# A change to a kernel

A Trainium2 kernel in raw Bass. Each change is traced through the code before it is run; then its result is given, and at the end why.

## The inputs

From the reference program:

~~~python
D_MODEL = 1024
BATCH = 1
SEQ = 512
DEPTH = 1
D_MIX = D_MODEL
ATTN_WIDTH = D_MIX // 2
SSM_WIDTH = D_MIX - ATTN_WIDTH
QK_NOPE_DIM = 128
QK_ROPE_DIM = 64
V_HEAD_DIM = 128
N_ATTN_HEADS = ATTN_WIDTH // V_HEAD_DIM
Q_RANK = D_MODEL // 4
KV_RANK = D_MODEL // 8
ROPE_THETA = 10000.0
Q_BLOCK = 128
SSM_GROUP_CH = 16
SSM_GROUPS = SSM_WIDTH // SSM_GROUP_CH
SSM_STATE = 64
DT_MIN = 1e-3
DT_MAX = 1e-1
EPS = 1e-6
SPLITS = (Q_RANK, KV_RANK, QK_ROPE_DIM, ATTN_WIDTH, SSM_WIDTH, SSM_WIDTH)
D_IN = sum(SPLITS)
DEPTH_2 = 2
HEAD_DIM = 64
N_NSA_HEADS = 8
N_NSA_KV = 2
NSA_GROUP = N_NSA_HEADS // N_NSA_KV
N_FOX_HEADS = 8
MIX_WIDTH = (N_NSA_HEADS + N_FOX_HEADS) * HEAD_DIM
N_BRANCH = 3
CMP_LEN = 32
CMP_STRIDE = 16
CMP_HIDDEN = 256
SEL_BLOCK = 64
SEL_TOPK = 16
WINDOW = 512
SEL_Q_BLOCK = 32
ROPE_THETA_2 = 500000.0
ROPE_DIMS = HEAD_DIM // 4
D_FF = 4 * D_MODEL
NORM_EPS = 1e-6
NEG_INF = -1e30
FORCED_SCORE = 1e4
NSA_Q_COLS = N_NSA_HEADS * HEAD_DIM
def setup_inputs(seed=0):
    out = dict(first_inputs(seed))
    for name, value in second_inputs(seed + 1).items():
        if name != "x":
            out[name + "_2"] = value
    return out
def setup_inputs(seed=0):
    import zlib
    import numpy as np
    out = dict(_drawn_inputs(seed))
    spreads = {}
    factors = {'s5_lam_re': 200.0,
     'b_glu': 8.0,
     'b_nsa_gate_2': 36.326,
     'cmp_pos_k_2': 8.0,
     'cmp_b1_k_2': 64.0,
     'cmp_b2_k_2': 200.0,
     'cmp_b1_v_2': 8.0,
     'cmp_b2_v_2': 6.528,
     's5_lam_im': 24.896,
     's5_log_dt': 26.168,
     's5_b_re': 34.376,
     's5_b_im': 34.432,
     's5_c_re': 34.008,
     's5_c_im': 34.472}
    for name, (base, spread) in spreads.items():
        noise = np.random.default_rng([zlib.crc32(name.encode()), seed]).standard_normal(out[name].shape)
        drawn = base * np.exp(spread * noise) if base else spread * noise
        out[name] = __import__('jax').numpy.asarray(drawn.astype(out[name].dtype))
    for name, factor in factors.items():
        out[name] = (out[name] * factor).astype(out[name].dtype)
    return out
~~~

## The kernel

This version passes the check below. Parts that the changes do not touch are left out, as marked.

~~~python
# ... lines 1 to 5 stand in the diff
F32 = mybir.dt.float32
I32 = mybir.dt.int32
ALU = mybir.AluOpType
ACT = mybir.ActivationFunctionType
AX_X = mybir.AxisListType.X
P = 128
SEQ = 512
# ... lines 13 to 19 left out
G, CH, ST = 32, 16, 64
L = 8
NC = SEQ // L
NQ, GQ = 4, 8
# ... lines 24 to 58 left out
def constants():
# ... lines 60 to 69 left out
    col = np.zeros((P, 8), np.float32)
    col[:, 0] = np.tile(inv1, 4)
    col[:, 1] = np.tile(np.repeat([-1.0, 1.0], 32), 2)
    col[:, 2] = np.repeat([-1.0, 1.0], ST)
    return {
        "c_ident": np.eye(P, dtype=np.float32), "c_tri": tri, "c_cmask": cmask.reshape(P, T * 32),
        "c_valid": valid, "c_cos2": c2, "c_sin2": s2, "c_col": col,
# ... lines 77 to 82 stand in the diff
    "pos_in bglu_in angle trig rope_tab rope_ps rope_done "
    "bc_in cT_ps cT b_bar m1 m1T_ps w1T m3 tap_ps taps toep st_ps st_sb turn_ps turned state y_ps y_sb yT_ps yp "
# ... lines 85 to 94 left out
DG = 2 * G
DQ = 2 * GQ
NK = L + 1
def one_units(a, unit, colblock, quad, t_blocks, sem):
# ... lines 99 to 106 left out
    pieces = []
    for k in range(2):
        pieces.append((("q", k * 768, H1, NOPE), w[k, :, :, 0:NOPE]))
        pieces.append((("q", k * 768 + 512, H1, ROPE1), w[k, :, :, NOPE:NOPE + ROPE1]))
    unit("uq", 4, pieces, sem.rq_ps, 2)
# ... lines 112 to 114 left out
def build(nc, a, out, first=True, second=True):
# ... lines 116 to 124 left out
        "mixT_ps mixT_act mixT_dve up_ps relu relu_sq down "
        "act_chain dve_chain pool_chain out_done").split()
# ... lines 127 to 133 stand in the diff
            return ctx.enter_context(nc.sbuf_tensor(name, [parts, *free], F32))
        ps = [ctx.enter_context(nc.psum_tensor(f"ps{b}", [P, 512], F32)) for b in range(8)]
# ... lines 136 to 138 left out
        ident, swap2 = sb("ident", P), sb("swap2", P)
# ... lines 140 to 155 left out
        BIGW = 28672
        BIG = sb("BIG", BIGW)
        def carve(at, *shape):
            n = int(np.prod(shape))
            assert at + n <= BIGW, (at, n)
            v = BIG[:, at:at + n]
# ... lines 162 to 187 left out
        R_NORM, R_B1, R_POS, R_B2K, R_BF = 19, 51, 59, 123, 125
        def t_blocks(w, n):
# ... lines 190 to 196 stand in the diff
            unit(name, 4, pieces, sema, value)
        if first:
            one_units(a, unit, colblock, quad, t_blocks, sem)
        B1 = int(first)
        if second:
            for l in range(DEPTH):
                w = a["w_in_2"][l]
                at = 0
                pieces = []
                for c, n in ((C_VS, P), (C_VW, P), (C_GATE, NGATE), (C_FF, 8)):
                    pieces.append(((at, n), t_blocks(w, (c, c + n))))
                    at += n
                pj = lambda n: NPJ * l + n + 1
                quad(f"n1_{l}", pieces, sem.proj, pj(3))
# ... lines 211 to 232 left out
        by_name, at, owner, loads = {}, 0, [None] * NS, [0] * NS
        for u in units:
# ... lines 235 to 241 stand in the diff
                owner[s] = u
            loads[u.slot] += 16 * len(u.pieces)
            u.landed = loads[u.slot]
            by_name[u.name] = u
            at += u.slots
        def slots(u):
            return WR[:, u.slot:u.slot + u.slots, :].rearrange("p s n -> p (s n)")
        def arrived(pe, name):
            u = by_name[name]
            pe.wait_ge(wring[u.slot], u.landed)
            return slots(u)
        def block_of(name, pe, width=P):
            return arrived(pe, name).rearrange("p (k c) -> p k c", c=width)
        def norm_squares(act, v, x_count):
            for t in range(T):
                act.wait_ge(*x_count(t))
                if v or t:
                    act.wait_ge(sem.sq, T * v + t)
                if v and t == 0:
                    act.wait_ge(sem.rstd, T * v)
                nc.scalar.activation(junk if v + V0 else BIG[:, 6144:6144 + D], X[:, t, :], ACT.Square, accum_out=ss[:, t:t + 1]).then_inc(sem.sq, 1)
        def norm_rstd(pool, v):
            for t in range(T):
# ... lines 265 to 267 left out
                pool_link(nc.gpsimd.tensor_scalar(ms[:, t:t + 1], ss[:, t:t + 1], 1.0 / D, EPS, ALU.mult, ALU.add))
# ... lines 269 to 274 left out
        def norm_transpose(pe, v, t):
            pe.wait_ge(sem.xn, T * v + t + 1)
            for half in range(2):
# ... lines 278 to 280 left out
                for k in range(4):
                    last = nc.tensor.transpose(ps[i % 4][:, P * k:P * k + P],
                                               xn[:, t % 2, 512 * half + P * k:512 * half + P * k + P], ident[:])
                last.then_inc(sem.xT, 1)
        def norm_evacuate(dve, v, t, chunked):
            g0 = R_PRE1 if chunked else R_NORM + 8 * (v + V0 - 1)
            for half in range(2):
# ... lines 288 to 290 left out
                if chunked:
# ... lines 292 to 295 left out
                else:
                    last = nc.vector.tensor_tensor(
                        HT[:, 4 * half:4 * half + 4, P * t:P * t + P],
                        ps[i % 4][:].rearrange("p (k n) -> p k n", k=4),
                        gain[:, :, None].to_broadcast([P, 4, P]), ALU.mult)
                last.then_inc(sem.hT, 1)
        def norm_dve(dve, v, chunked=False):
            norm_scale(dve, v, 0)
            norm_scale(dve, v, 1)
            for t in range(T):
                norm_evacuate(dve, v, t, chunked)
                if t + 2 < T:
                    norm_scale(dve, v, t + 2)
# ... lines 309 to 318 left out
        def post_factor(pool, w, tile_half):
            last_e = {tile_half(e)[0]: e for e in range(8)}
            for t in range(T):
# ... lines 322 to 324 left out
                pool_link(nc.gpsimd.tensor_tensor(pms[:, t:t + 1], pss[:, t, 0:1], pss[:, t, 1:2], ALU.add))
                pool_link(nc.gpsimd.tensor_scalar(pms[:, t:t + 1], pms[:, t:t + 1], 1.0 / D, EPS, ALU.mult, ALU.add))
                nc.gpsimd.tensor_tensor(prstd[:, t:t + 1], pms[:, t:t + 1], neghalf[:, 0:1], ALU.pow)\
                    .then_inc(sem.post_rstd, 1)
        def post_add(dve, w, tile_half):
            dve.wait_ge(sem.postgain_in, 16 * (w + 1))
            last_e = {tile_half(e)[0]: e for e in range(8)}
            def add(t):
                dve.wait_ge(sem.post_rstd, T * w + t + 1)
                dve.wait_ge(sem.post_y, 8 * w + last_e[t] + 1)
                nc.vector.scalar_tensor_tensor(X[:, t, :], Y[:, t, :], prstd[:, t:t + 1], X[:, t, :],
                                               ALU.mult, ALU.add).then_inc(sem.x_new, 1)
            waiting = []
            for e in range(8):
# ... lines 339 to 342 left out
                if e == last_e[t]:
                    waiting.append(t)
                if len(waiting) > 1:
                    add(waiting.pop(0))
            for t in waiting:
                add(t)
# ... lines 349 to 359 left out
        def dve_link(ins, eng=nc.vector):
            chains["dve"] += 1
            ins.then_inc(sem.dve_chain, 1)
            eng.wait_ge(sem.dve_chain, chains["dve"])
# ... lines 364 to 371 left out
        if first:
# ... lines 373 to 376 left out
            UT = carve(9216, G, NC)
            W1 = carve(11264, DQ, P)
# ... lines 379 to 385 stand in the diff
            SA, SV = carve(21888, DQ, NC), carve(22912, DQ, NC)
            B1_, B2_ = carve(23936, DQ, CH), carve(24192, DQ, CH)
            BB, BW = carve(24448, DQ, CH), carve(24704, DQ, CH)
            C1_, C2_ = carve(24960, 2, P), carve(25216, 2, P)
# ... lines 390 to 399 stand in the diff
            DK = BIG[0:CH, 28400:28528].rearrange("p (g n) -> p g n", g=GQ)
            DECAY = BIG[:, 28528:28592]
            zss, zms, zrs = BIG[:, 28592:28594], BIG[:, 28594:28596], BIG[:, 28596:28604].rearrange("p (t n) -> p t n", n=2)
            QN, KN = carve(8192, H1, SEQ), carve(10240, H1, SEQ)
            QR, V1 = carve(12288, 2, SEQ), carve(13312, T, WIDE)
            COS1, SIN1 = BIG[:, 15360:15872], BIG[:, 15872:16384]
# ... lines 406 to 408 left out
            GTMP, BGLU = carve(24576, 2, WIDE), BIG[:, 25600:26112]
            ANG, ROT = carve(26112, 2, SEQ), carve(27136, 2, SEQ)
# ... lines 411 to 417 stand in the diff
        def one_small():
            return [(col[:], a["c_col"]), (swap1[:], a["c_swap1"]), (turn[:], a["c_turn"])]
        def one_params_dma(act):
# ... lines 421 to 424 left out
            act.dma_start(LDT, a["s5_log_dt"].rearrange("a d g -> a (d g)").to_broadcast([P, DG])).then_inc(sem.par_in, 16)
            act.dma_start(DROW, a["s5_d"][0].rearrange("(g h) -> g h", h=CH)).then_inc(sem.par_in, 16)
        def one_bc_dma(act, q):
            if q:
                act.wait_ge(sem.b_bar, q)
                act.wait_ge(sem.cT_ps, q)
            gs_ = slice(GQ * q, GQ * q + GQ)
            for d in range(2):
                re, im = (a[n][0, d, gs_].rearrange("g p h -> p g h") for n in ("s5_b_re", "s5_b_im"))
                for dst, parts in ((B1_, (re, im)), (B2_, (im, re))):
                    for o in range(2):
                        act.dma_start(dst[ST * o:ST * o + ST, GQ * d:GQ * d + GQ, :], parts[o]).then_inc(sem.bc_in, 16)
                re, im = (a[n][0, d, gs_].rearrange("g h p -> (g h) p") for n in ("s5_c_re", "s5_c_im"))
                for order, parts in enumerate(((re, im), (im, re))):
                    for o in range(2):
                        act.dma_start(CN[:, 2 * order + d, ST * o:ST * o + ST], parts[o]).then_inc(sem.bc_in, 16)
        N_BC = 16 * 2 * 8
        def one_pe(pe):
            pe.wait_ge(sem.par_in, 16 * 6)
            for i in range(2):
                nc.tensor.transpose(ps[6][:, DG * i:DG * i + DG], LAM[:, i, :], ident[0:DG, 0:DG])
            nc.tensor.transpose(ps[6][0:CH, P:P + G], DROW, ident[0:G, 0:G]).then_inc(sem.par_ps, 1)
# ... lines 447 to 460 left out
            pe.wait_ge(sem.par, 1)
            for b in range(4):
                for g in range(8):
                    last = nc.tensor.transpose(ps[4 + b][:, NC * g:NC * g + NC], U8[:, 8 * b + g, :], ident[0:NC, 0:NC])
# ... lines 465 to 468 left out
            for m in range(T):
# ... lines 470 to 472 left out
                for k in range(4):
                    last = nc.tensor.transpose(ps[4 + m][:, P * k:P * k + P], ZN[:, m % 2, P * k:P * k + P], ident[:])
# ... lines 475 to 506 stand in the diff
                    lo = ps[4 + b][0:CH, P * j:P * j + P]
                    nc.tensor.matmul(lo, BB[:, GQ + g, :], M3[:, GQ + g, CH:NK * CH], start=True, stop=True)
                    nc.tensor.matmul(lo[:, P - CH:P], BB[:, g, :], M3[:, g, 0:CH], start=False, stop=True,
                                     skip_group_check=True)
# ... lines 511 to 536 stand in the diff
                last = nc.tensor.matmul(y[:, 0:NC - 1], M3[:, GQ + g, 0:L * CH], SV[:, GQ + g, 0:NC - 1][:, ::-1],
# ... lines 538 to 544 stand in the diff
                    last = nc.tensor.transpose(ps[4 + b][0:NC, P * j:P * j + P], YS[:, NC * g:NC * g + NC], ident[:])
                last.then_inc(sem.yT_ps, 1)
        def glu_pe(pe):
            pe.wait_ge(sem.ge, 1)
            pe.wait_ge(sem.yp, 2 * NQ)
            pe.wait_ge(sem.y_sb, NQ)
            pe.wait_ge(sem.turned, 4 * NQ)
            for m in range(T):
                for k in range(4):
                    last = nc.tensor.transpose(ps[m][:, P * k:P * k + P], YG[:, m, P * k:P * k + P], ident[:])
# ... lines 555 to 561 left out
        def latent_pe(pe):
            wq = arrived(pe, "uq")
# ... lines 564 to 594 left out
        def attention_pe(pe):
# ... lines 596 to 600 left out
            for u in range(NU1 + 4):
                if u < NU1:
# ... lines 603 to 605 left out
                    tok = slice(P * m, P * m + P)
# ... lines 607 to 611 left out
                if 0 <= w < NU1:
# ... lines 613 to 615 left out
                    for b in range(T):
                        last = nc.tensor.transpose(ps[3 + w % 2][:, P * b:P * b + P], PR1[:, w % 2, P * b:P * b + P], ident[:])
# ... lines 618 to 644 left out
        TT2 = nc.vector.tensor_tensor
        TS = nc.vector.tensor_scalar
        def reduce_angle(x, t1, t2):
            dve_link(TS(t1, x, 1.0 / TWO_PI, ROUND, ALU.mult, ALU.add))
            dve_link(TS(t1, t1, ROUND, None, ALU.subtract))
            for part in (PI2_A, PI2_B, PI2_C):
                dve_link(nc.vector.scalar_tensor_tensor(x, t1, -part, x, ALU.mult, ALU.add))
            dve_link(TS(t1, x, PI_SAFE, -PI_SAFE, ALU.min, ALU.max))
            dve_link(TS(t2, t1, -1.0, None, ALU.mult))
            dve_link(TT2(t2, t2, t1, ALU.max))
            return TS(t2, t2, -1.0, float(np.float32(np.pi / 2)), ALU.mult, ALU.add)
        def cmul(out_c, out_s, ac, as_, bc, bs, t1, t2):
# ... lines 657 to 661 left out
            dve_link(TT2(out_s, out_s, t2, ALU.add))
        def one_params(dve):
            LR, LI, TH, ER, SN, CS_, DEN, T1, T2 = (PA[:, i, :] for i in range(9))
            UC, US, EA = PA[:, 9:18, :], PA[:, 18:27, :], PA[:, 27:36, :]
            dve.wait_ge(sem.par_ps, 1)
            TS(LR, ps[6][:, 0:DG], -1e-4, None, ALU.min)
            nc.vector.tensor_copy(LI, ps[6][:, DG:2 * DG])
            dve_link(nc.vector.tensor_copy(DT_, ps[6][0:CH, P:P + G]))
# ... lines 670 to 677 left out
            dve_link(TS(T1, T1, 1.0, None, ALU.subtract))
# ... lines 679 to 682 left out
            dve_link(TT2(CRE, CRE, T2, ALU.add))
# ... lines 684 to 686 left out
            dve_link(TT2(DEN, DEN, T1, ALU.add))
# ... lines 688 to 690 left out
            dve_link(TS(CIM, CIM, col[:, 2:3], None, ALU.mult))
# ... lines 692 to 696 left out
            while n < L:
                b = lambda v: v[:, n:n + 1, :].to_broadcast([P, n, DG])
                t1, t2 = TMP[:, 0:n * DG].rearrange("p (n g) -> p n g", g=DG), TMP[:, 512:512 + n * DG].rearrange("p (n g) -> p n g", g=DG)
# ... lines 700 to 706 left out
            for n in range(5):
                c, s = WP[:, 0, n, :], WP[:, 1, n, :]
                cmul(WP[:, 0, n + 1, :], WP[:, 1, n + 1, :], c, s, c, s, TMP[:, 0:DG], TMP[:, DG:2 * DG])
            nc.vector.tensor_copy(T1, T1).then_inc(sem.par, 1)
            dve.wait_ge(sem.par, 1)
        def by_group(v, q, d):
            return v[:, :, G * d + GQ * q:G * d + GQ * q + GQ].rearrange("p k g -> p g k")
        def s5_prepare(dve, q):
            def pg(v, width):
                w = v.rearrange("p (d g) -> p d g", d=2)[:, :, GQ * q:GQ * q + GQ]
                return w[:, :, :, None].to_broadcast([P, 2, GQ, width])
            four = lambda v: v.rearrange("p (d g) n -> p d g n", d=2)
            if q:
                dve.wait_ge(sem.state, 3 * q)
            nc.vector.memset(CC[:, :, 0:1], 1.0)
            dve_link(nc.vector.memset(SS_[:, :, 0:1], 0.0))
            for s in range(6):
                n = 2 ** s
                t = TMP[:, 0:DQ * n].rearrange("p (d g n) -> p d g n", d=2, n=n)
                t2 = four(SA)[:, :, :, 0:n]
# ... lines 727 to 730 left out
            if q:
                dve.wait_ge(sem.tap_ps, 2 * q)
# ... lines 733 to 737 left out
            dve_link(TT2(t2, pg(CIM, CH), four(B1_), ALU.mult))
            TT2(four(BB), four(BB), t, ALU.add)
# ... lines 740 to 746 stand in the diff
                t = TMP[:, 0:GQ * P].rearrange("p (g k n) -> p g k n", g=GQ, n=CH)
                ar = by_group(AR, q, d)[:, :, step][:, :, :, None].to_broadcast([P, GQ, L, CH])
                ai = by_group(AI, q, d)[:, :, step][:, :, :, None].to_broadcast([P, GQ, L, CH])
                bb = BB[:, GQ * d:GQ * d + GQ, None, :].to_broadcast([P, GQ, L, CH])
                bw = BW[:, GQ * d:GQ * d + GQ, None, :].to_broadcast([P, GQ, L, CH])
                TT2(m, ar, bb, ALU.mult)
                dve_link(TT2(t, ai, bw, ALU.mult))
                last = nc.vector.scalar_tensor_tensor(
                    M1[:, GQ * d:GQ * d + GQ, :].rearrange("p g n -> p (g n)"), TMP[:, 0:GQ * P], col[:, 2:3],
                    M1[:, GQ * d:GQ * d + GQ, :].rearrange("p g n -> p (g n)"), ALU.mult, ALU.add)
                if d == 0:
# ... lines 758 to 770 stand in the diff
                ar = by_group(AR, q, d)[:, :, step][:, :, :, None].to_broadcast([P, GQ, NK, CH])
                ai = by_group(AI, q, d)[:, :, step][:, :, :, None].to_broadcast([P, GQ, NK, CH])
                c1 = C1_[:, d, :].rearrange("p (g n) -> p g n", g=GQ)[:, :, None, :].to_broadcast([P, GQ, NK, CH])
                c2 = C2_[:, d, :].rearrange("p (g n) -> p g n", g=GQ)[:, :, None, :].to_broadcast([P, GQ, NK, CH])
                TT2(m, ar, c1, ALU.mult)
                dve_link(TT2(t, ai, c2, ALU.mult))
                last = TT2(m, m, t, ALU.add)
                if d == 0:
                    dve_link(last)
# ... lines 780 to 803 stand in the diff
                                                        SV[:, GQ * d + g, :], 0.0, ALU.mult, ALU.add)
                last.then_inc(sem.state, 1)
            for d in range(2):
                dve.wait_ge(sem.state, 3 * q + d + 1)
                dve.wait_ge(sem.turn_ps, 4 * q + d + 3)
                TT2(flat(SV, d), flat(CC, d), flat(SA, d), ALU.mult)
                dve_link(TT2(ps[2 + d][:], ps[2 + d][:], flat(SS_, d), ALU.mult))
# ... lines 811 to 816 stand in the diff
                for i in range(2):
                    c = CH * (GQ * q + 4 * b)
                    dst = YP[NC * i:NC * i + NC, :, c:c + 4 * CH].rearrange("p m (g n) -> p m g n", g=4)
# ... lines 820 to 827 stand in the diff
            for m in range(T):
                dve.wait_ge(sem.za_rstd, m + 1)
# ... lines 830 to 832 left out
                TS(z[:, 0:256], ps[m][:, 0:256], zrs[:, m, 0:1], None, ALU.mult)
                TS(z[:, 256:384], ps[m][:, 256:384], zrs[:, m, 1:2], None, ALU.mult)
                nc.vector.tensor_copy(z[:, 384:448], ps[m][:, 384:448])
                nc.vector.tensor_copy(z[:, 448:512], ps[m][:, 384:448]).then_inc(sem.zn, 1)
# ... lines 837 to 845 stand in the diff
            dve.wait_ge(sem.pos_in, 16)
            dve.wait_ge(sem.bglu_in, 16)
            ang = ANG[:, 0, :]
            dve_link(nc.vector.tensor_copy(ANG[:, 1, :].rearrange("p (i c) -> p i c", i=L), POS.rearrange("p (c i) -> p i c", i=L)))
            dve_link(TS(ang, ANG[:, 1, :], col[:, 0:1], None, ALU.mult))
            reduce_angle(ang, ROT[:, 0, :], ROT[:, 1, :]).then_inc(sem.angle, 1)
            dve.wait_ge(sem.trig, 2)
            TS(SIN1, SIN1, col[:, 1:2], None, ALU.mult).then_inc(sem.rope_tab, 1)
            dve.wait_ge(sem.rope_tab, 1)
            for m in range(T):
# ... lines 856 to 858 left out
                TT2(GTMP[:, m % 2, :], ps[4 + m][:], BGLU, ALU.add).then_inc(sem.glu_x, 1)
# ... lines 860 to 862 left out
            for r in range(3):
# ... lines 864 to 868 left out
                TT2(raw, ROT[:, r % 2, :], ps[b][:], ALU.add).then_inc(sem.rope_done, 1)
# ... lines 870 to 873 left out
            for u in range(NU1 + 4):
# ... lines 875 to 886 left out
                if z >= 0 and z % 4 == 3:
# ... lines 888 to 892 left out
                    for m in range(T):
                        last = TS(O1[:, m, P * h:P * h + P], ps[5 + h % 2][:, P * m:P * m + P], r[:, m:m + 1], None, ALU.mult)
# ... lines 895 to 904 left out
        def mix1_copy(dve, i, m, row, k0):
            dve.wait_ge(sem.m1ix_ps, i + 1)
            dst = HT[:, k0:k0 + 4, :].rearrange("p k (c i) -> p k i c", i=L)[:, :, 2 * m:2 * m + 2, :]
            for k in range(4):
                last = TS(dst[:, k, :, :], ps[i][:, P * k:P * k + P].rearrange("p (i c) -> p i c", i=2),
                          cols[:, row + k:row + k + 1], None, ALU.mult)
            last.then_inc(sem.m1ix, 1)
        def znT_copy(dve, m):
            dve.wait_ge(sem.znT_ps, m + 1)
            src = ps[4 + m][:].rearrange("p (k n) -> p k n", k=4)
            TT2(ZT[:, 0:3, P * m:P * m + P], src[:, 0:3, :], cols[:, R_QN:R_QN + 3, None].to_broadcast([P, 3, P]), ALU.mult)
# ... lines 916 to 918 left out
            TT2(YG[:, m, :], YG[:, m, :], GTMP[:, m % 2, :], ALU.mult).then_inc(sem.glu_y, 1)
# ... lines 920 to 925 stand in the diff
            act.wait_ge(sem.par_exp, 1)
            for k in range(NK):
                nc.scalar.activation(EA[:, k, :], ER, ACT.Exp, scale=float(k)).then_inc(sem.amp, 1)
# ... lines 929 to 937 stand in the diff
                    dst = U8[:, :, CH * (2 * m + i):CH * (2 * m + i) + CH]
                    last = nc.scalar.activation(dst, ps[m][NC * i:NC * i + NC, :].rearrange("p (g n) -> p g n", g=G), ACT.Copy)
# ... lines 940 to 943 left out
            for m in range(T):
# ... lines 945 to 947 left out
                act_link(nc.scalar.activation(JUNK_Z[:, 0:256], ps[m][:, 0:256], ACT.Square, accum_out=zss[:, 0:1]))
                nc.scalar.activation(JUNK_Z[:, 0:128], ps[m][:, 256:384], ACT.Square, accum_out=zss[:, 1:2]).then_inc(sem.za_sq, 1)
                if m < T - 1:
                    act.wait_ge(sem.za_sq, m + 1)
# ... lines 952 to 957 stand in the diff
                    if b == 0:
# ... lines 959 to 980 stand in the diff
            act.dma_start(POS, a["positions"].to_broadcast([P, SEQ])).then_inc(sem.pos_in, 16)
            act.dma_start(BGLU, a["b_glu"].to_broadcast([P, WIDE])).then_inc(sem.bglu_in, 16)
# ... lines 983 to 988 left out
            for h in range(H1):
                act.wait_ge(sem.qn_ps, h + 1)
                nc.scalar.activation(QN[:, h, :], ps[h][:], ACT.Copy, scale=-SCALE1).then_inc(sem.qn, 1)
            for r in range(2):
                act.wait_ge(sem.rq_ps, r + 1)
                nc.scalar.activation(QR[:, r, :], ps[4 + r][:], ACT.Copy, scale=-SCALE1).then_inc(sem.rq, 1)
            for h in range(H1):
                act.wait_ge(sem.kn_ps, h + 1)
                nc.scalar.activation(KN[:, h, :], ps[h][:], ACT.Copy).then_inc(sem.kn, 1)
            for m in range(T):
                act.wait_ge(sem.v1_ps, m + 1)
                nc.scalar.activation(V1[:, m, :], ps[m][:], ACT.Copy).then_inc(sem.v1, 1)
# ... lines 1001 to 1016 left out
        def one_pool(pool):
            norm_rstd(pool, 0)
            for m in range(T):
                pool.wait_ge(sem.za_sq, m + 1)
                pool_link(nc.gpsimd.tensor_scalar(zms[:, 0:1], zss[:, 0:1], 1.0 / Q_RANK, EPS, ALU.mult, ALU.add))
                pool_link(nc.gpsimd.tensor_scalar(zms[:, 1:2], zss[:, 1:2], 1.0 / KV_RANK, EPS, ALU.mult, ALU.add))
                nc.gpsimd.tensor_tensor(zrs[:, m, :], zms, neghalf[:, 0:2], ALU.pow).then_inc(sem.za_rstd, 1)
            for o in range(2):
                for m in range(T):
                    pool.wait_ge(sem.mixer_sq, T * o + m + 1)
                    pool_link(nc.gpsimd.tensor_scalar(ams[:, m:m + 1], ass[:, o, m:m + 1], 1.0 / WIDE, EPS, ALU.mult, ALU.add))
# ... lines 1028 to 1030 left out
        def q_of(kind, h, t):
            tok = slice(P * t, P * t + P)
# ... lines 1033 to 1342 left out
        def x_tile(i, t):
            n = B1 + i
            return (sem.x_new, T * (n - 1) + t + 1) if n else (x_in[t], 16)
        def two_dve(dve, l):
# ... lines 1347 to 1379 left out
            def cmp_softmax(t):
# ... lines 1381 to 1394 left out
                nc.vector.tensor_tensor(pv, pv, csum[:, :, None].to_broadcast([P, NH, 32]), ALU.mult).then_inc(sem.cs_p, 1)
# ... lines 1396 to 1416 left out
            nc.vector.tensor_tensor_scan(ffc[:], ones[0:8, 0:1].to_broadcast([8, SEQ]), ffz[:], 0.0, ALU.mult, ALU.add).then_inc(sem.ff_cum, 1)
# ... lines 1418 to 1432 left out
            for u in range(NU + 4):
                if u < NU:
# ... lines 1435 to 1441 left out
                    nc.vector.tensor_tensor_reduce(SM[:, u % 3, 0:w], ps[u % 3][:, 0:w], tri[:, SEQ - w:SEQ], 1.0,
                                                   3.0e38, ALU.add, ALU.min, mn[:, t:t + 1]).then_inc(sem.s_masked, 1)
# ... lines 1444 to 1451 left out
                if z >= 0 and z % 4 == 3:
# ... lines 1453 to 1461 left out
                    for t in range(T):
# ... lines 1463 to 1466 left out
                        else:
                            last = nc.vector.scalar_tensor_tensor(dst, src, r[:, t:t + 1], dst, ALU.mult, ALU.add)
# ... lines 1469 to 1472 left out
            norm_dve(dve, v + 1)
            post_add(dve, w0 + 1, MLP)
        def two_pool(pool, l):
# ... lines 1476 to 1482 left out
            for i in range(2):
                pool.wait_ge(sem.proj_sb, NPJ * l + 5 + i)
                r0 = R_POS + 32 * i + LP * l
                for g in range(KVG):
                    src = window(X2[i], g)
                    last = nc.gpsimd.tensor_tensor(E[i][:, :, NCMP * g:NCMP * g + NCMP], src,
                                                   cols[:, r0:r0 + LP, None].to_broadcast([P, LP, NCMP]), ALU.add)
# ... lines 1490 to 1521 left out
        for l in range(DEPTH):
            small += [(gbias[:, l, :], a["b_nsa_gate_2"][l:l + 1, :].to_broadcast([P, NGATE])),
                      (b2v[:, l, :], a["cmp_b2_v_2"][l:l + 1, :].to_broadcast([P, HD])),
# ... lines 1525 to 1530 left out
        block = ctx.enter_context(nc.Block())
        @block.sync
        def _(sp):
            for u in units:
                for s, n in u.free:
                    sp.wait_ge(s, n)
                for where, src in u.pieces:
                    dst = slots(u)
                    if where is not None:
                        width = 512 if u.slots == 4 else P
# ... lines 1541 to 1545 left out
                    elif len(src.shape) == 3:
                        dst = dst.rearrange("p (k c) -> p k c", c=src.shape[2])[:, 0:src.shape[1], :]
# ... lines 1548 to 1553 stand in the diff
            nc.gpsimd.memset(neghalf[:], -0.5).then_inc(sem.const_set, 1)
            nc.gpsimd.memset(rows[:], 0.0).then_inc(sem.wrows_zero, 1)
# ... lines 1556 to 1567 left out
        def _(act):
            act.dma_start(ident[:], a["c_ident"]).then_inc(sem.consts_in, 16)
# ... lines 1570 to 1583 left out
            def post_gain(w, src):
                if w:
                    act.wait_ge(sem.post_y, 8 * w)
                act.dma_start(postg[:], src.to_broadcast([P, D])).then_inc(sem.postgain_in, 16)
# ... lines 1588 to 1597 left out
        def _(pe):
            pe.wait_ge(sem.consts_in, 16)
            pe.wait_ge(sem.rows_in, N_ROWS)
            nc.tensor.transpose(ps[7][:, 0:ROWS], rows[:], ident[:]).then_inc(sem.cols_ps, 1)
# ... lines 1602 to 1626 left out
def kernel(**inputs):
    import numpy as _np
    import concourse.bacc as _bacc
    from concourse import mybir as _mybir
    from concourse.bass_utils import run_bass_kernel_spmd as _run
# ... lines 1632 to 1636 left out
    for name, value in given.items():
        arrays[f"in_{name}"] = value
        aps[name] = nc.dram_tensor(f"in_{name}", value.shape, _mybir.dt.from_np(value.dtype), kind="ExternalInput").ap()
# ... lines 1640 to 1643 left out
~~~

## The check

Each version is built for the chip and then run in the instruction-level simulator with its race detector on. The run must end, and the outputs must be finite and agree with the reference within bounds. A version can fail by a data race, a semaphore race, a deadlock, NaN or inf, wrong values, a read of memory that it has not written, or a refusal by the build. The simulator fills memory that was never written with NaN and refuses most reads of bytes that still belong to an earlier tile.

## Change 1, to the kernel above

~~~diff
--- before.py
+++ after.py
@@ -1,5 +1,5 @@
 from contextlib import ExitStack
-from types import SimpleNamespace
+from collections import namedtuple
 import numpy as np
 import concourse.bass as bass
 from concourse import mybir
@@ -77,6 +77,13 @@
         "c_swap2": swap_matrix(HD, HD // 8), "c_swap1": swap_matrix(ROPE1, ROPE1 // 2),
         "c_turn": swap_matrix(P, ST, -1.0),
     }
+class Unit:
+    def __init__(self, name, slots, pieces, used):
+        self.name, self.slots = name, slots
+        self.pieces = pieces
+        self.used = used
+        self.slot = self.landed = 0
+        self.free = []
 ONE_SEMS = (
     "par_in par_ps par dt_e par_exp par_trig amp "
     "u_ps u_sb uT_ps uT gs_ps gs za_ps za_sq za_rstd zn znT_ps znT ga_ps ga "
@@ -127,7 +134,7 @@
     if first:
         names += ONE_SEMS
     with ExitStack() as ctx:
-        sem = SimpleNamespace(**{n: ctx.enter_context(nc.semaphore("s_" + n)) for n in names})
+        sem = namedtuple("Semaphores", names)(*[ctx.enter_context(nc.semaphore("s_" + n)) for n in names])
         wring = [sem.wring0, sem.wring1, sem.wring2, sem.wring3, sem.wring4, sem.wring5, sem.wring6, sem.wring7]
         x_in = [sem.x_in0, sem.x_in1, sem.x_in2, sem.x_in3]
         def sb(name, *free, parts=P):
@@ -190,7 +197,7 @@
             return w.rearrange("(k p) c -> p k c", p=P)[:, :, n[0]:n[1]]
         units = []
         def unit(name, slots, pieces, sema, value):
-            units.append(SimpleNamespace(name=name, slots=slots, pieces=pieces, used=(sema, value)))
+            units.append(Unit(name, slots, pieces, (sema, value)))
         def colblock(name, w, c, n, sema, value):
             unit(name, 1, [((0, n), t_blocks(w, (c, c + n)))], sema, value)
         def quad(name, pieces, sema, value):
@@ -235,7 +242,6 @@
             if at % NS + u.slots > NS or (u.slots == 4 and at % 4):
                 at += (-at) % 4
             u.slot = at % NS
-            u.free = []
             for s in range(u.slot, u.slot + u.slots):
                 if owner[s] is not None and owner[s].used not in u.free:
                     u.free.append(owner[s].used)
@@ -379,7 +385,7 @@
             M3 = carve(13312, DQ, NK * CH)
             U8 = BIG[0:NC, 11264:11264 + G * P].rearrange("p (g n) -> p g n", g=G)
             M1 = carve(15616, DQ, L * CH)
-            KT = BIG[0:CH, 15616:15616 + GQ * 240].rearrange("p (g n) -> p g n", g=GQ)
+            KT = BIG[0:CH, 11264:11264 + GQ * 240].rearrange("p (g n) -> p g n", g=GQ)
             TMP = BIG[:, 17664:17664 + 1152]
             TT = carve(18816, GQ, P)
             CC, SS_ = carve(19840, DQ, NC), carve(20864, DQ, NC)
@@ -390,10 +396,10 @@
             CN = carve(25472, 4, P)
             AR, AI = carve(25984, NK, DG), carve(26560, NK, DG)
             WP = BIG[:, 27136:27136 + 2 * 6 * DG].rearrange("p (a n g) -> p a n g", a=2, n=6)
-            YS = BIG[:, 17664:17664 + 512]
+            YS = BIG[:, 8192:8192 + 512]
             LAM = BIG[0:DG, 27904:28160].rearrange("p (a n) -> p a n", a=2)
             DROW = BIG[0:G, 28160:28176]
-            PA = BIG[:, 13312:15616].rearrange("p (n g) -> p n g", g=DG)
+            PA = BIG[:, 19840:22144].rearrange("p (n g) -> p n g", g=DG)
             LDT = BIG[:, 28176:28240]
             CRE, CIM = BIG[:, 28240:28304], BIG[:, 28304:28368]
             DT_ = BIG[0:CH, 28368:28400]
@@ -411,7 +417,7 @@
             POS = BIG[:, 24576:25088].bitcast(I32)
             JUNK1 = BIG[:, 28160:28672]
             KRT = ZT[:, 3, :]
-            JUNK_Z = BIG[:, 17664:17664 + 256]
+            JUNK_Z = BIG[:, 6144:6144 + 256]
             col = sb("col", 8)
             swap1, turn = sb("swap1", P), sb("turn", P)
             ass, ams, ars = sb("ass", 2, T), sb("ams", T), sb("ars", 2, T)
@@ -475,32 +481,55 @@
                 last.then_inc(sem.znT_ps, 1)
             pe.wait_ge(sem.ga, T)
             pe.wait_ge(sem.znT, T)
+            s5_pe_front(pe, 0)
             for q in range(NQ):
-                s5_pe(pe, q)
+                s5_pe_states(pe, q)
+                s5_pe_outputs(pe, q)
+                if q + 1 < NQ:
+                    s5_pe_front(pe, q + 1)
             glu_pe(pe)
             latent_pe(pe)
             attention_pe(pe)
             mix_pe(pe)
-        def s5_pe(pe, q):
+        def s5_pe_front(pe, q):
             pe.wait_ge(sem.bc_in, N_BC * (q + 1))
             if q:
-                pe.wait_ge(sem.yp, 2 * q)
+                pe.wait_ge(sem.taps, q)
             for j in range(4):
-                last = nc.tensor.transpose(ps[4][:, P * j:P * j + P], CN[:, j, :], ident[:])
+                last = nc.tensor.transpose(ps[7][:, P * j:P * j + P], CN[:, j, :], ident[:])
             last.then_inc(sem.cT_ps, 1)
             pe.wait_ge(sem.m1, q + 1)
             if q:
-                pe.wait_ge(sem.y_sb, q)
+                pe.wait_ge(sem.st_sb, 2 * q)
                 pe.wait_ge(sem.turned, 4 * q)
             for b in range(4):
                 for j in range(4):
                     last = nc.tensor.transpose(ps[b][:, P * j:P * j + P], M1[:, 4 * b + j, :], ident[:])
                 last.then_inc(sem.m1T_ps, 1)
+        def s5_pe_states(pe, q):
+            pe.wait_ge(sem.w1T, 4 * (q + 1))
+            for d in range(2):
+                for g in range(GQ):
+                    u = UT[:, GQ * q + g, :]
+                    last = nc.tensor.matmul(ps[d][:, NC * g:NC * g + NC], W1[:, GQ * d + g, :], u[:, ::-1] if d else u,
+                                            start=True, stop=True)
+                last.then_inc(sem.st_ps, 1)
+            def by_minus_i(r):
+                for d in range(2):
+                    if r == 0:
+                        pe.wait_ge(sem.st_sb, 2 * q + d + 1)
+                    else:
+                        pe.wait_ge(sem.state, 3 * q + d + 1)
+                        pe.wait_ge(sem.turned, 4 * q + d + 1)
+                    nc.tensor.matmul(ps[2 + d][:], turn[:], SA[:, GQ * d:GQ * d + GQ, :].rearrange("p g c -> p (g c)"),
+                                     start=True, stop=True).then_inc(sem.turn_ps, 1)
+            by_minus_i(0)
             pe.wait_ge(sem.m3, q + 1)
             pe.wait_ge(sem.cT, q + 1)
             pe.wait_ge(sem.b_bar, q + 1)
             if q:
-                pe.wait_ge(sem.taps, q)
+                pe.wait_ge(sem.yp, 2 * q)
+                pe.wait_ge(sem.y_sb, q)
             for b in range(2):
                 for j in range(4):
                     g = 4 * b + j
@@ -511,26 +540,12 @@
                     last = nc.tensor.matmul(ps[6 + b][0:CH, 112 * j:112 * j + 112], BB[:, g, :], M3[:, g, CH:L * CH],
                                             start=True, stop=True)
                 last.then_inc(sem.tap_ps, 1)
-            pe.wait_ge(sem.w1T, 4 * (q + 1))
-            for d in range(2):
-                for g in range(GQ):
-                    u = UT[:, GQ * q + g, :]
-                    last = nc.tensor.matmul(ps[d][:, NC * g:NC * g + NC], W1[:, GQ * d + g, :], u[:, ::-1] if d else u,
-                                            start=True, stop=True)
-                last.then_inc(sem.st_ps, 1)
-            for r in range(2):
-                for d in range(2):
-                    if r == 0:
-                        pe.wait_ge(sem.st_sb, 2 * q + d + 1)
-                    else:
-                        pe.wait_ge(sem.state, 3 * q + d + 1)
-                        pe.wait_ge(sem.turned, 4 * q + d + 1)
-                    nc.tensor.matmul(ps[2 + d][:], turn[:], SA[:, GQ * d:GQ * d + GQ, :].rearrange("p g c -> p (g c)"),
-                                     start=True, stop=True).then_inc(sem.turn_ps, 1)
+            by_minus_i(1)
+        def s5_pe_outputs(pe, q):
             pe.wait_ge(sem.toep, 128 * (q + 1))
             pe.wait_ge(sem.state, 3 * q + 3)
             for g in range(GQ):
-                y = ps[0][:, NC * g:NC * g + NC]
+                y = ps[6][:, NC * g:NC * g + NC]
                 nc.tensor.matmul(y, TT[:, g, :], UT[:, GQ * q + g, :], start=True, stop=True)
                 nc.tensor.matmul(y[:, 1:NC], M3[:, g, CH:NK * CH], SV[:, g, 0:NC - 1], start=False, stop=True,
                                  skip_group_check=True)
@@ -538,7 +553,6 @@
                                         start=False, stop=True, skip_group_check=True)
             last.then_inc(sem.y_ps, 1)
             pe.wait_ge(sem.y_sb, q + 1)
-            pe.wait_ge(sem.taps, q + 1)
             for b in range(2):
                 for j in range(4):
                     g = 4 * b + j
@@ -740,7 +754,7 @@
             TT2(four(BW), four(BW), t2, ALU.subtract).then_inc(sem.b_bar, 1)
             dve.wait_ge(sem.b_bar, q + 1)
             if q:
-                dve.wait_ge(sem.toep, 128 * q)
+                dve.wait_ge(sem.m1T_ps, 4 * q)
             for d in range(2):
                 step = slice(L - 1, None, -1) if d == 0 else slice(0, L)
                 m = M1[:, GQ * d:GQ * d + GQ, :].rearrange("p g (k n) -> p g k n", n=CH)
@@ -758,13 +772,17 @@
                     dve_link(last)
             last.then_inc(sem.m1, 1)
             dve.wait_ge(sem.m1, q + 1)
+        def s5_turn_c(dve, q):
             dve.wait_ge(sem.cT_ps, q + 1)
-            TS(C1_.rearrange("p a n -> p (a n)"), ps[4][:, 0:256], col[:, 2:3], -1.0, ALU.mult, ALU.mult)
-            TS(C2_.rearrange("p a n -> p (a n)"), ps[4][:, 256:512], -1.0, None, ALU.mult).then_inc(sem.cT, 1)
+            TS(C1_.rearrange("p a n -> p (a n)"), ps[7][:, 0:256], col[:, 2:3], -1.0, ALU.mult, ALU.mult)
+            TS(C2_.rearrange("p a n -> p (a n)"), ps[7][:, 256:512], -1.0, None, ALU.mult).then_inc(sem.cT, 1)
             dve.wait_ge(sem.cT, q + 1)
+        def s5_taps_basis(dve, q):
             if q:
                 dve.wait_ge(sem.y_ps, q)
             for d in range(2):
+                if q and d:
+                    s5_outputs(dve, q - 1)
                 step = slice(0, NK) if d == 0 else slice(NK - 1, None, -1)
                 m = M3[:, GQ * d:GQ * d + GQ, :].rearrange("p g (k n) -> p g k n", n=CH)
                 t = TMP[:, 0:GQ * NK * CH].rearrange("p (g k n) -> p g k n", g=GQ, n=CH)
@@ -780,24 +798,26 @@
             last.then_inc(sem.m3, 1)
             dve.wait_ge(sem.m3, q + 1)
         def s5_main(dve, q):
-            for b in range(2):
-                dve.wait_ge(sem.tap_ps, 2 * q + b + 1)
-                r = slice(4 * b, 4 * b + 4)
-                if b == 0:
-                    dve.wait_ge(sem.m1T_ps, 4 * (q + 1))
-                nc.vector.tensor_copy(KT[:, r, 0:P], ps[4 + b][0:CH, :].rearrange("p (g n) -> p g n", g=4))
-                dve_link(nc.vector.tensor_copy(KT[:, r, P:P + 112], ps[6 + b][0:CH, 0:448].rearrange("p (g n) -> p g n", g=4)))
-            dve_link(TT2(DK, ident[0:CH, None, 0:CH].to_broadcast([CH, GQ, CH]),
-                         DT_[:, GQ * q:GQ * q + GQ, None].to_broadcast([CH, GQ, CH]), ALU.mult))
-            TT2(KT[:, :, P - CH:P], KT[:, :, P - CH:P], DK, ALU.add).then_inc(sem.taps, 1)
             flat = lambda v, d: v[:, GQ * d:GQ * d + GQ, :].rearrange("p g c -> p (g c)")
-            for d in range(2):
+            def turn_back(d):
                 dve.wait_ge(sem.st_sb, 2 * q + d + 1)
                 TT2(flat(SV, d), flat(CC, d), flat(SA, d), ALU.mult)
                 dve.wait_ge(sem.turn_ps, 4 * q + d + 1)
                 dve_link(TT2(ps[2 + d][:], ps[2 + d][:], flat(SS_, d), ALU.mult))
                 TT2(flat(SV, d), flat(SV, d), ps[2 + d][:], ALU.add).then_inc(sem.turned, 1)
                 dve.wait_ge(sem.turned, 4 * q + d + 1)
+            turn_back(0)
+            for b in range(2):
+                dve.wait_ge(sem.tap_ps, 2 * q + b + 1)
+                r = slice(4 * b, 4 * b + 4)
+                nc.vector.tensor_copy(KT[:, r, 0:P], ps[4 + b][0:CH, :].rearrange("p (g n) -> p g n", g=4))
+                dve_link(nc.vector.tensor_copy(KT[:, r, P:P + 112], ps[6 + b][0:CH, 0:448].rearrange("p (g n) -> p g n", g=4)))
+            dve_link(TT2(DK, ident[0:CH, None, 0:CH].to_broadcast([CH, GQ, CH]),
+                         DT_[:, GQ * q:GQ * q + GQ, None].to_broadcast([CH, GQ, CH]), ALU.mult))
+            TT2(KT[:, :, P - CH:P], KT[:, :, P - CH:P], DK, ALU.add).then_inc(sem.taps, 1)
+            for d in range(2):
+                if d:
+                    turn_back(1)
                 for g in range(GQ):
                     dg = G * d + GQ * q + g
                     last = nc.vector.tensor_tensor_scan(SA[:, GQ * d + g, :], DECAY[:, dg:dg + 1].to_broadcast([P, NC]),
@@ -811,6 +831,7 @@
                 TT2(flat(SV, d), flat(SV, d), ps[2 + d][:], ALU.subtract).then_inc(sem.turned, 1)
                 dve.wait_ge(sem.turned, 4 * q + d + 3)
             nc.vector.tensor_copy(DK[:, 0, 0:1], DK[:, 0, 0:1]).then_inc(sem.state, 1)
+        def s5_outputs(dve, q):
             for b in range(2):
                 dve.wait_ge(sem.yT_ps, 2 * q + b + 1)
                 src = ps[4 + b][0:NC, :].rearrange("p (g m i n) -> p i m g n", g=4, m=T, i=2)
@@ -820,8 +841,9 @@
                     last = nc.vector.tensor_copy(dst, src[:, i, :, :, :])
                 last.then_inc(sem.yp, 1)
         def one_dve(dve):
+            norm_dve(dve, 0, chunked=True)
             one_params(dve)
-            norm_dve(dve, 0, chunked=True)
+            s5_prepare(dve, 0)
             for b in range(4):
                 dve.wait_ge(sem.uT_ps, b + 1)
                 nc.vector.tensor_copy(UT[:, 8 * b:8 * b + 8, :], ps[4 + b][:].rearrange("p (g c) -> p g c", g=8)).then_inc(sem.uT, 1)
@@ -837,9 +859,15 @@
                 if m >= 1:
                     znT_copy(dve, m - 1)
             znT_copy(dve, T - 1)
+            s5_turn_c(dve, 0)
+            s5_taps_basis(dve, 0)
             for q in range(NQ):
-                s5_prepare(dve, q)
                 s5_main(dve, q)
+                if q + 1 < NQ:
+                    s5_prepare(dve, q + 1)
+                    s5_turn_c(dve, q + 1)
+                    s5_taps_basis(dve, q + 1)
+            s5_outputs(dve, NQ - 1)
             for m in range(T):
                 dve.wait_ge(sem.geT_ps, m + 1)
                 nc.vector.tensor_copy(GT_[:, :, P * m:P * m + P], ps[m][:].rearrange("p (k n) -> p k n", k=4)).then_inc(sem.geT, 1)
@@ -920,6 +948,7 @@
         def one_act(act, post_gain):
             one_params_dma(act)
             one_bc_dma(act, 0)
+            norm_squares(act, 0, lambda t: x_tile(-1, t))
             act.wait_ge(sem.par_in, 16 * 6)
             nc.scalar.activation(LDT, LDT, ACT.Exp).then_inc(sem.dt_e, 1)
             EA, CS_, SN, T1, T2, ER = PA[:, 27:36, :], PA[:, 5, :], PA[:, 4, :], PA[:, 7, :], PA[:, 8, :], PA[:, 3, :]
@@ -929,9 +958,7 @@
             act.wait_ge(sem.par_exp, 2)
             nc.scalar.activation(SN, T1, ACT.Sin).then_inc(sem.par_trig, 1)
             nc.scalar.activation(CS_, T2, ACT.Sin).then_inc(sem.par_trig, 1)
-            norm_squares(act, 0, lambda t: x_tile(-1, t))
             post_gain(0, a["post_norm_g"])
-            act.wait_ge(sem.par, 1)
             for m in range(T):
                 act.wait_ge(sem.u_ps, m + 1)
                 for i in range(2):
@@ -952,6 +979,9 @@
             for m in range(T):
                 act.wait_ge(sem.ga_ps, m + 1)
                 nc.scalar.activation(GA[:, m, :], ps[m][:], ACT.Silu).then_inc(sem.ga, 1)
+            def turn_outputs(q):
+                act.wait_ge(sem.y_ps, q + 1)
+                nc.scalar.activation(YS, ps[6][:], ACT.Copy).then_inc(sem.y_sb, 1)
             for q in range(NQ):
                 for b in range(4):
                     act.wait_ge(sem.m1T_ps, 4 * q + b + 1)
@@ -959,22 +989,22 @@
                         act.wait_ge(sem.uT_ps, 4)
                         if q:
                             act.wait_ge(sem.st_ps, 2 * q)
+                            act.wait_ge(sem.toep, 128 * q)
                     nc.scalar.activation(W1[:, 4 * b:4 * b + 4, :], ps[b][:].rearrange("p (g n) -> p g n", g=4), ACT.Copy)\
                         .then_inc(sem.w1T, 1)
+                if q:
+                    turn_outputs(q - 1)
+                for d in range(2):
+                    act.wait_ge(sem.st_ps, 2 * q + d + 1)
+                    nc.scalar.activation(SA[:, GQ * d:GQ * d + GQ, :], ps[d][:].rearrange("p (g c) -> p g c", g=GQ), ACT.Copy)\
+                        .then_inc(sem.st_sb, 1)
                 act.wait_ge(sem.taps, q + 1)
                 if q:
                     act.wait_ge(sem.y_ps, q)
                 for i in range(L):
                     c = CH * (L - 1 - i)
                     act.dma_start(TT[CH * i:CH * i + CH, :, :], KT[:, :, c:c + P]).then_inc(sem.toep, 16)
-                if q + 1 < NQ:
-                    one_bc_dma(act, q + 1)
-                for d in range(2):
-                    act.wait_ge(sem.st_ps, 2 * q + d + 1)
-                    nc.scalar.activation(SA[:, GQ * d:GQ * d + GQ, :], ps[d][:].rearrange("p (g c) -> p g c", g=GQ), ACT.Copy)\
-                        .then_inc(sem.st_sb, 1)
-                act.wait_ge(sem.y_ps, q + 1)
-                nc.scalar.activation(YS, ps[0][:], ACT.Copy).then_inc(sem.y_sb, 1)
+            turn_outputs(NQ - 1)
             act.wait_ge(sem.yp, 2 * NQ)
             nc.scalar.activation(YG, YP, ACT.Gelu_apprx_tanh).then_inc(sem.ge, 1)
             act.wait_ge(sem.state, 3 * NQ)
@@ -1548,6 +1578,9 @@
                     else:
                         dst = dst[:, 0:src.shape[1]]
                     sp.dma_start(dst, src).then_inc(wring[u.slot], 16)
+                if u.name == "uq":
+                    for q in range(1, NQ):
+                        one_bc_dma(sp, q)
             sp.wait_ge(sem.out_done, 16 * T)
         @block.gpsimd
         def _(pool):
~~~

### Trace

1. Hunks in order.
 - Import: `namedtuple` replaces `SimpleNamespace`.
 - `Unit` class: slot, landed and free are set at construction. `sem` becomes a namedtuple over `names`.
 - `u.free = []` is removed from the slot loop.
 - `KT` moves from column 15616 to 11264, `YS` from 17664 to 8192, `PA` from 13312 to 19840, `JUNK_Z` from 17664 to 6144.
 - PE: `s5_pe` splits into `s5_pe_front`, `s5_pe_states` and `s5_pe_outputs`. C transposes go to ps[7] and y to ps[6]. The waits on `taps`, `yp`, `y_sb` and `st_sb` are rearranged.
 - DVE: prepare waits on `m1T_ps`; `s5_turn_c`, `s5_taps_basis` and `s5_outputs` are split out; `turn_back` is interleaved; `norm_dve` and `s5_prepare(dve, 0)` come earlier.
 - ACT: `norm_squares` comes earlier, the `par` wait is dropped, W1 gains a `toep` wait, YS copies go through `turn_outputs`, and the bc DMAs leave this queue.
 - SP: `one_bc_dma(sp, q)` for q = 1..3 after unit "uq".

2. Host code. `Unit(name, slots, pieces, (sema, value))` fills every attribute the printed code reads: `name, slots, pieces, used, slot, landed, free`. Each unit passes the slot loop once, so building `free` in the constructor equals the removed line. A namedtuple refuses duplicate field names; the names printed show none, and part of the list is left out.

3. PA at 19840: 36 * 64 = 2304 columns, to 22144. It overlaps CC (19840), SS_ (20864) and SA's first 256 columns. Could DVE write CC while PA is live? ACT's last writes into PA are SN and CS_, signalled by `par_trig`. The parameters end with `tensor_copy(T1, T1).then_inc(sem.par, 1)` and `dve.wait_ge(sem.par, 1)`, and `s5_prepare(dve, 0)` follows on that queue. The dropped `act.wait_ge(sem.par, 1)` guarded U8 (11264 to 15360) against old PA at 13312; they no longer overlap.

4. KT at 11264 lies inside W1 (11264 to 13312). KT is written after `tap_ps`. The tap matmuls stand after both state matmul groups on PE, and the Trainium skill's TensorE page says matmuls complete in program order, so the W1 reads are over. W1's next write has `act.wait_ge(sem.toep, 128 * q)`, so the KT reads by DMA are over too. M3 over U8 at 13312 is written after DVE has waited `uT_ps` to 4.

5. YS at 8192 and JUNK_Z at 6144: the carves below 9216 are left out, so what else lives there is not shown. QN at 8192 is written by ACT after `qn_ps`, which PE raises behind the YS transposes.

6. PSUM banks. C transposes into ps[7] wait for `taps` q, the last read of the previous taps. Taps into ps[6] and ps[7] wait for `cT` q+1 and `y_sb` q. Taps into ps[4] and ps[5] wait for `yp` 2q. y into ps[6] waits for `toep` 128(q+1), which lies behind `taps` q+1. The bank reuse is covered.

7. `turned` and `state` order at q = 0. DVE: `turn_back(0)` gives turned 1, then taps, scan d=0 gives state 1, `turn_back(1)` gives turned 2, scan d=1 gives state 2. PE `by_minus_i(1)` asks state 1 with turned 1, then state 2 with turned 2. DVE then takes turn_ps 3 and 4 and raises turned 4 and state 3. No cycle here.

8. SP's bc loads: for q = 1 SP waits `b_bar` 1 and `cT_ps` 1, both raised in the q = 0 work. PE has passed `bc_in` 256 before `cT_ps` 1, so the increments of different q do not mix.

9. Now the first trip of the pipeline over PE and ACT together. PE order in `one_pe`: front(0), states(0), outputs(0), front(1), states(1), and so on.
 - front(0): `cT_ps` = 1, then `m1T_ps` = 4.
 - ACT, q = 0: takes m1T_ps 1..4 and raises `w1T` to 4. `if q: turn_outputs(q - 1)` is skipped. It copies SA twice (`st_sb` 2), waits `taps` 1, and issues eight DMAs (`toep` 128).
 - PE states(0) runs through taps and both turn rounds.
 - PE outputs(0): toep 128, state 3, eight groups into ps[6], `last.then_inc(sem.y_ps, 1)`, so y_ps = 1. The next line, kept as context, is `pe.wait_ge(sem.y_sb, q + 1)`, that is y_sb >= 1.

10. Who raises y_sb to 1? The only printed increment is in `turn_outputs`, `activation(YS, ps[6][:], ACT.Copy).then_inc(sem.y_sb, 1)`. For output 0 ACT calls it at loop trip q = 1, after the four W1 copies of that trip. Those begin with `act.wait_ge(sem.m1T_ps, 4 * q + b + 1)`: at q = 1, b = 0 this is m1T_ps >= 5.

11. Who raises m1T_ps to 5? Only the M1 transposes in `s5_pe_front(pe, 1)`. In the loop that call comes after `s5_pe_outputs(pe, q)`, so PE reaches it only beyond y_sb >= 1. PE waits for ACT's YS copy; ACT waits for PE's next M1 transposes. Both queues are in order, and neither wait can be passed by another engine's increment.

12. Could DVE or SP break the cycle? DVE after `s5_main(0)` does `s5_prepare(1)`, whose `m1T_ps` wait is only 4; it then waits `cT_ps` 2 in `s5_turn_c`, which is also front(1). SP waits for `cT_ps` 2 before its q = 2 loads, or for slots. Neither raises y_sb or m1T_ps. The last trip would have escaped through `turn_outputs(NQ - 1)` after the loop, but q = 0 already stops.

13. Does something earlier fail first? Moving `norm_squares` ahead on ACT and `norm_dve` ahead of the parameters forms no loop in the printed lines: the squares need only x_in, and the parameters then need DVE and ACT in turn. The covered overlaps of steps 3, 4 and 6 show no unordered pair. The unseen carves leave some doubt about JUNK_Z.

14. Weighing: the cycle PE `y_sb >= 1` against ACT `m1T_ps >= 5` holds on every schedule and is met at the end of the first quarter. A fault in the unseen carves is only possible. The forecast is a hang.

Verdict before the run: it deadlocks (chance of passing: 3 in 100).

### Result

The version deadlocked.

~~~text
DeadlockException: Deadlock detected!
simulate(): machine quiescent with 35 timeline(s) still parked — deadlock:
  core 0 I-1172: parked on SemWait { wait: SyncWait { sync_type: semaphore, id: 213, ant_name: Some("s_m1T_ps"), wait_mode: sem_ge_imm, wait_value: Some(5), wait_reg: None }, receive_overhead_ns: 4 }
  core 0 I-3111: parked on SemWait { wait: SyncWait { sync_type: semaphore, id: 225, ant_name: Some("s_y_sb"), wait_mode: sem_ge_imm, wait_value: Some(1), wait_reg: None }, receive_overhead_ns: 29 }
  core 0 I-571: parked on SemWait { wait: SyncWait { sync_type: semaphore, id: 235, ant_name: Some("s_mixer_sq"), wait_mode: sem_ge_imm, wait_value: Some(1), wait_reg: None }, receive_overhead_ns: 35 }
[cut]
~~~

## Trying a fix

Steps 9 to 11 found it: I-1172 parks on `s_m1T_ps` 5, ACT's first W1 wait of trip 1, and I-3111 on `s_y_sb` 1, PE's wait in `s5_pe_outputs(pe, 0)`. `turn_outputs(q - 1)` must precede ACT's W1 waits. The rest is cut.

~~~diff
--- before.py
+++ after.py
@@ -984,4 +984,6 @@
                 nc.scalar.activation(YS, ps[6][:], ACT.Copy).then_inc(sem.y_sb, 1)
             for q in range(NQ):
+                if q:
+                    turn_outputs(q - 1)
                 for b in range(4):
                     act.wait_ge(sem.m1T_ps, 4 * q + b + 1)
@@ -993,6 +995,4 @@
                     nc.scalar.activation(W1[:, 4 * b:4 * b + 4, :], ps[b][:].rearrange("p (g n) -> p g n", g=4), ACT.Copy)\
                         .then_inc(sem.w1T, 1)
-                if q:
-                    turn_outputs(q - 1)
                 for d in range(2):
                     act.wait_ge(sem.st_ps, 2 * q + d + 1)
~~~

At trip 1 ACT first waits `y_ps` 1, which needs only `toep` 128 and `state` 3 from quarter 0. It then raises `y_sb` 1, PE transposes YS and enters front(1), and `m1T_ps` 5 follows. Counts per semaphore stay the same, and the YS rewrite still stands behind the next `y_ps`. What remains is a fault the hang hid, likeliest in the left-out carves around YS and JUNK_Z or in the bc loads on SP. Passing is likely. Chance of passing: 85 in 100.

The patched version passed the check.

The run confirms that the hang is gone and that no second fault showed in the check; the patched version was not run on a chip. It cures the fault. ACT gains no order, since its W1 waits were already behind PE's `y_sb` wait. "must precede" is too strong: PE could run `s5_pe_front(pe, q + 1)` before that wait. With the patch, as in change 1, those M1 transposes stay behind the YS copy.

## Why change 1 failed

The code decides the case: when two in-order queues each wait for an instruction that the other issues only behind its own wait, neither moves again.

The earlier kernel copied YS in the same ACT trip, after `act.wait_ge(sem.y_ps, q + 1)`, and that protected it: no wait for the next quarter's work stood ahead of the copy. `one_bc_dma(act, q + 1)` did stand ahead, but its waits on `b_bar` and `cT_ps` at q + 1 are met by quarter q.

A chip would hang too (not run): the Trainium skill's hang page lists unsatisfiable semaphore waits as a usual cause.

The trace in hindsight. Steps 9 to 11 decided it. Recounted: PA 36 * 64 = 2304 columns to 22144, KT 1920 inside W1's 2048, `toep` 8 * 16 = 128, `turned` 4 and `state` 3 per quarter; all agree.

Step 1's "the bc DMAs leave this queue" is too wide: `one_bc_dma(act, 0)` stays on ACT, and only q = 1 to 3 move to SP. Also false is step 13's "the squares need only x_in". For t ≥ 1 the code also waits `sem.sq` at t, which ACT itself raises, so no loop follows.

Step 5 misses a printed use below 9216: `norm_squares` names `BIG[:, 6144:6144 + D]`, on the same ACT queue as JUNK_Z. Otherwise step 5 and the JUNK_Z doubt rest on left-out carves. The deadlock does not settle them; the patched version keeps those moves and passed, which settles them for the check only.

To carry over. When a step moves behind other waits on an in-order queue, as in software pipelining, list the waits now ahead of it. Check that no increment they need is issued, on any queue, only behind a wait for that step's result.
